# A change to a kernel

A Trainium2 kernel in raw Bass. Each change is traced through the code before it is run; then its result is given, and at the end why.

## The inputs

From the reference program:

~~~python
D_MODEL = 1024
BATCH = 1
SEQ = 256
DEPTH = 2
DEC_BATCH = 8
DEC_SEQ = 4
PAST_LEN = 2048
PAGE_SIZE = 128
MLA_HEADS = 8
Q_LORA = 384
KV_LORA = 256
NOPE_DIM = 64
ROPE_DIM = 32
V_DIM = 64
ROPE_BASE = 10000.0
Q_BLOCK = 128
SSM_HEADS = 8
SSM_HEAD_DIM = 64
SSM_INNER = SSM_HEADS * SSM_HEAD_DIM
SSM_GROUPS = 2
SSM_STATE = 128
SSM_CONV = 4
SSM_CONV_DIM = SSM_INNER + 2 * SSM_GROUPS * SSM_STATE
SSD_CHUNK = 128
MIX_AB_IN = Q_LORA + KV_LORA + ROPE_DIM + SSM_INNER + SSM_CONV_DIM + SSM_HEADS
MIX_AB_OUT = MLA_HEADS * V_DIM + SSM_INNER
CONF_CH = D_MODEL
CONF_K = 31
N_EXPERTS = 16
N_GROUPS = 4
TOP_K = 2
D_EXPERT = 256
DN_ALPHA = (2 * DEPTH) ** 0.25
DN_BETA = (8 * DEPTH) ** -0.25
EPS = 1e-6
kernel_name = 'hybrid_mla_ssd_conformer_moe_step'
~~~

The reference program's inputs, by name, type and shape:

~~~text
x_prompt: float32 [1, 256, 1024]
x_sample: float32 [8, 4, 1024]
cache_ckv: float32 [1, 160, 128, 256]
cache_kpe: float32 [1, 160, 128, 32]
state_ssm: float32 [1, 8, 8, 64, 128]
state_ssm_conv: float32 [1, 8, 3, 1024]
state_conf_conv: float32 [1, 8, 30, 1024]
page_table: int32 [8, 16]
w_in_ab: float32 [1, 1024, 2216]
g_q_norm: float32 [1, 384]
g_kv_norm: float32 [1, 256]
w_uq: float32 [1, 384, 8, 96]
w_uk: float32 [1, 256, 8, 64]
w_uv: float32 [1, 256, 8, 64]
ssm_conv_w: float32 [1, 4, 1024]
ssm_conv_b: float32 [1, 1024]
ssm_dt_bias: float32 [1, 8]
ssm_a_log: float32 [1, 8]
ssm_d: float32 [1, 8]
ssm_norm_g: float32 [1, 512]
w_out_ab: float32 [1, 1024, 1024]
conf_w_in: float32 [1, 1024, 2048]
conf_b_in: float32 [1, 2048]
conf_dw_w: float32 [1, 31, 1024]
conf_dw_b: float32 [1, 1024]
conf_norm_g: float32 [1, 1024]
conf_norm_b: float32 [1, 1024]
conf_w_out: float32 [1, 1024, 1024]
conf_b_out: float32 [1, 1024]
ln_mix_g: float32 [2, 1024]
ln_mix_b: float32 [2, 1024]
ln_ffn_g: float32 [2, 1024]
ln_ffn_b: float32 [2, 1024]
w_router: float32 [1024, 16]
router_bias: float32 [16]
moe_w_gate: float32 [2, 16, 1024, 256]
moe_w_up: float32 [2, 16, 1024, 256]
moe_w_down: float32 [2, 16, 256, 1024]
~~~

## The kernel

This version passes the check below. Parts that the changes do not touch are left out, as marked.

~~~python
from contextlib import ExitStack
import numpy as np
import concourse.bass as bass
from concourse import mybir
F32 = mybir.dt.float32
I32 = mybir.dt.int32
ALU = mybir.AluOpType
ACT = mybir.ActivationFunctionType
AX = mybir.AxisListType.X
P = 128
D = 1024
KC = D // P
SEQ = 256
NB, NS = 8, 4
T = SEQ + NB * NS
TILES = ((0, 128), (128, 128), (256, 32))
H = 8
QL, R, E_PE, VD = 384, 256, 32, 64
NSTATE = 128
NP = 16
NEG = -1.0e30
# ... lines 22 to 24 left out
NE = 16
CAP = 64
MAX_EXTRA = 8
SLOT_ROWS = (NE + MAX_EXTRA) * CAP
NOBODY = 1 << 20
KW = 31
HIST = KW - 1
# ... lines 32 to 38 stand in the diff
        cols[name] = (at, at + w)
        at += w
    return cols, at
CONST, NCONST = const_layout()
def constants():
    c = np.zeros((P, NCONST), np.float32)
    i = np.arange(P)
    def put(name, value):
        a, b = CONST[name]
        value = np.asarray(value, np.float32)
        c[:value.shape[0], a:b] = value.reshape(value.shape[0], b - a)
# ... lines 50 to 56 left out
    same = (k[:, None] // NS) == (k[None, :] // NS)
# ... lines 58 to 63 left out
    for g in range(2):
        ok = ((k[None, :] // NS) == (4 * g + row_b[:, None])) & ((k[None, :] % NS) <= row_s[:, None])
        new[:, g] = np.where(ok, 0.0, NEG)
    put("mask_new", new)
# ... lines 68 to 70 left out
    inv = np.float32(10000.0) ** (-np.arange(16, dtype=np.float32) / np.float32(16))
    ang = pos.astype(np.float32)[:, :, None] * inv[None, None, :]
# ... lines 73 to 80 stand in the diff
    put("eps", np.full((P, 1), EPS))
    put("item_thr", np.broadcast_to(np.tile(np.arange(1, 5) * CAP, NE), (P, 64)))
    put("item_k", np.broadcast_to(np.arange(MAX_EXTRA), (P, MAX_EXTRA)))
    return c
def param_layout():
    widths = [("g_q", 3), ("conv_w", 32), ("conv_b", 8), ("g_y", 4), ("d_skip", 4), ("dt_bias", 8),
              ("a_log", 8), ("b_in", 16), ("dw_w", 8 * KW), ("dw_b", 8), ("gn", 8), ("bn", 8),
# ... lines 88 to 94 left out
class Chain:
    def __init__(self, engine, sem):
        self.engine, self.sem, self.count = engine, sem, 0
    def step(self, instruction):
        self.count += 1
        instruction.then_inc(self.sem, 1)
        self.engine.wait_ge(self.sem, self.count)
def hybrid_trunk(nc, a, o):
    ctx = ExitStack()
    with ctx:
        def sb(name, cols, dt=F32):
            return ctx.enter_context(nc.sbuf_tensor(name, [P, cols], dt))
        def sem(name):
            return ctx.enter_context(nc.semaphore(name))
        ps = [ctx.enter_context(nc.psum_tensor(f"bank{i}", [P, 512], F32)) for i in range(8)]
        X = sb("x_tok", 3 * D)[:].rearrange("p (t d) -> p t d", t=3)
# ... lines 111 to 115 left out
        slot_t = sb("slots", 3 * 6144)
        M = sb("mixer", 24472)
        small = sb("small", 640)
        ints = sb("ints", 64, I32)
        def cst(name, rows=P):
            lo, hi = CONST[name]
            return C[0:rows, lo:hi]
        def prm(name):
            lo, hi = PARAM[name]
            return PM[:, lo:hi]
# ... lines 126 to 132 left out
        ident, ones = cst("ident"), cst("ones")
# ... lines 134 to 170 left out
        S = at(M, 0, 2080)
# ... lines 172 to 186 left out
        ld_const, ld_x, ld_xT, ld_wtok, ld_wq, ld_hist = map(sem, (
            "ld_const", "ld_x", "ld_xT", "ld_wtok", "ld_wq", "ld_hist"))
        ld_h0, ld_wout, ld_rows = map(sem, ("ld_h0", "ld_wout", "ld_rows"))
        ring_ld = [sem(f"ring_ld{i}") for i in range(4)]
        zeroed, tok_mm, tok_kept, piece_mm, hq_kept, ch_kept = map(sem, (
            "zeroed", "tok_mm", "tok_kept", "piece_mm", "hq_kept", "ch_kept"))
        sq_ready, sum_mm, std_ready, hq_ready, kv_ready, kvT_mm, kvT_kept = map(sem, (
            "sq_ready", "sum_mm", "std_ready", "hq_ready", "kv_ready", "kvT_mm", "kvT_kept"))
        conv_ready, xb_ready, dt_z, dt_ln, dtA_ready = map(sem, (
            "conv_ready", "xb_ready", "dt_z", "dt_ln", "dtA_ready"))
        acs_kept, row_mm, seg_ready, decay_ready, e_ready = map(sem, (
            "acs_kept", "row_mm", "seg_ready", "decay_ready", "e_ready"))
        xs_mm, dx_ready, bt_mm, bt_kept, bm_ready, cb_mm, m_ready = map(sem, (
            "xs_mm", "dx_ready", "bt_mm", "bt_kept", "bm_ready", "cb_mm", "m_ready"))
        ydiag_mm, state_mm, h1_ready, yoff_mm, h2_ready, sstate_mm, sstate_kept = map(sem, (
            "ydiag_mm", "state_mm", "h1_ready", "yoff_mm", "h2_ready", "sstate_mm", "sstate_kept"))
        y_gated, y_ready = map(sem, ("y_gated", "y_ready"))
        stored = sem("stored")
        dve_step, act_step, pool_step = map(sem, ("dve_step", "act_step", "pool_step"))
        n_stored = [0]
        eps = cst("eps")
        qn_mm, q_kept, kvT_act, qa_mm, qa_act, qa_dve, qpT_mm, qpT_kept = map(sem, (
            "qn_mm", "q_kept", "kvT_act", "qa_mm", "qa_act", "qa_dve", "qpT_mm", "qpT_kept"))
        pscore_mm, pmax_ready, pexp_ready, prob_ready, probT_mm, probT_kept, po_mm, po_kept = map(sem, (
            "pscore_mm", "pmax_ready", "pexp_ready", "prob_ready", "probT_mm", "probT_kept", "po_mm",
            "po_kept"))
        s_mm, s_kept, s_new, s_max, s_exp, sT_mm, sT_kept, so_mm, so_kept, soT_mm, soT_kept = map(sem, (
            "s_mm", "s_kept", "s_new", "s_max", "s_exp", "sT_mm", "sT_kept", "so_mm", "so_kept", "soT_mm", "soT_kept"))
        slot_ld = [sem(f"slot_ld{n}") for n in range(6)]
        kv_ld = ring_ld + slot_ld[0:4]
        v_used, omla_mm, cat_kept, h2_stored, h0_stored, ckv_stored, conv_stored, ld_pages = map(sem, (
# ... lines 218 to 254 left out
        def products_attention(pe):
# ... lines 256 to 289 left out
            def prompt_scores(h):
# ... lines 291 to 293 left out
                for lo, q0, n in ((0, 0, P), (P, P, SEQ)):
# ... lines 295 to 297 left out
                    nc.tensor.matmul(b[:, lo + n - P:lo + n], ident, cst("mask_q"), start=False, stop=False,
                                     skip_group_check=True)
# ... lines 300 to 345 left out
            for g in range(2):
# ... lines 347 to 386 left out
                for m, c in enumerate(V_ORDER[g]):
                    for pg in range(2):
                        for j in range(4):
                            mm = nc.tensor.matmul(ps[4][32 * j:32 * j + 32, 0:R], PT[:, 2 * c + pg, 32 * j:32 * j + 32],
                                                  PAGES[c][:, j, pg, 0:R], start=(m == 0 and pg == 0), stop=False,
                                                  skip_group_check=True)
# ... lines 393 to 488 left out
        def dve_attention(dve, steps):
# ... lines 490 to 535 left out
            for g in range(2):
# ... lines 537 to 546 left out
                V.scalar_tensor_tensor(S[:, 2048:2080], ps[6][:, 0:32], SCALE,
                                       cst("mask_new")[:, 32 * g:32 * g + 32], ALU.mult, ALU.add).then_inc(s_new, 1)
# ... lines 549 to 560 left out
        out_mm, res_kept, ln_var, ln_std, ln_done, xt_mm, xt_kept = map(sem, (
            "out_mm", "res_kept", "ln_var", "ln_std", "ln_done", "xt_mm", "xt_kept"))
        x1_stored = sem("x1_stored")
        ln_norm = sem("ln_norm")
# ... lines 565 to 574 stand in the diff
        def ln_dve(dve, steps, s, t, nt):
            V = nc.vector
            st = LNS[0:nt, 20 * t:20 * t + 12].rearrange("p (a b) -> p a b", a=2)
            mv, rs = LNS[0:nt, 20 * t + 12:20 * t + 14], LNS[0:nt, 20 * t + 14:20 * t + 15]
            x = X[0:nt, t, :]
            for n in range(2):
                op = V.bn_stats(st[:, n, :], X[0:nt, t, n * 512:(n + 1) * 512])
# ... lines 582 to 594 left out
        def ln_act(act, s, t):
            nt = TILES[t][1]
            act.wait_ge(ln_var, 3 * s + t + 1)
            nc.scalar.activation(LNS[0:nt, 20 * t + 14:20 * t + 15], LNS[0:nt, 20 * t + 13:20 * t + 14], ACT.Sqrt,
                                 bias=cst("eps", nt)).then_inc(ln_std, 1)
        def ln_pool(pool, s, dst=None, done=None):
            G = nc.gpsimd
            pool.wait_ge(ld_rows, 32 * (s + 1))
            for t, (t0, nt) in enumerate(TILES):
                if t < 2:
                    pool.wait_ge(ln_norm, 3 * s + t + 1)
                    G.tensor_tensor(X[0:nt, t, :], X[0:nt, t, :], ROWS[0:nt, 0, :], ALU.mult).then_inc(pool_step, 1)
                    pool.wait_ge(pool_step, 2 * s + t + 1)
                    G.tensor_tensor(X[0:nt, t, :], X[0:nt, t, :], ROWS[0:nt, 1, :], ALU.add).then_inc(ln_done, 1)
                if dst is not None:
                    ln_finished(pool, s, t)
                    pool.dma_start(dst[t0:t0 + nt], X[0:nt, t, :]).then_inc(done, 16)
# ... lines 612 to 632 left out
        RT = M[:, 7936:9216]
        XG = at(M, 9216, 2, D)
        GY = at(M, 12184, 3, 2, D)
        XGT = at(xT_t, 0, 2, KC, 2 * CAP)
        yd = nc.dram_tensor("expert_rows", (SLOT_ROWS, D), F32).ap()
        xd = [nc.dram_tensor(f"x_rows{l}", (T, D), F32).ap() for l in range(2)]
        slots = [nc.dram_tensor(f"slot_tokens{l}", (SLOT_ROWS, 1), I32).ap() for l in range(2)]
        TID, DI = ints[:, 0:3], ints[:, 3:9]
        IDX, IDXX = ints[:, 9:17], ints[0:CAP, 17:17 + MAX_EXTRA]
        XE, XN = ints[:, 25:25 + MAX_EXTRA], ints[:, 33:35]
        tables_ready = sem("tables_ready")
        logit_mm, logit_exp, pick_ready, rank_mm, dest_ready, tok_scattered, xg_zero = map(sem, (
# ... lines 645 to 653 stand in the diff
                       "hs_ready": ("act", 3, 1), "ht_kept": ("act", 3, 2), "ys_kept": ("act", 3, 3),
                       "xgt_kept": ("dve", 2, 1), "hh_ready": ("dve", 2, 2)}
        def wait_extra(eng, l, step, i):
            who, n, k = EXTRA_STEPS[step]
            eng.wait_ge(EX[l][who], i * n + k)
# ... lines 659 to 665 left out
            return w_slot(15) if u else w_slot(5)
        def weights(w):
# ... lines 668 to 674 stand in the diff
                with eng.If(n_extra > 1):
                    body(1, 1)
                    with eng.Fori(1, MAX_EXTRA // 2) as q:
                        for u in range(2):
                            with eng.If(q * 2 + u < n_extra):
# ... lines 680 to 682 left out
        def loads_moe(sp, l):
# ... lines 684 to 710 left out
            for n in range(NW, NE):
                sp.wait_ge(y_mm, 16 * l + n - NW + 1)
                load(l, n)
            def body(i, u):
                e = sp.value_load(XE[0:1, bass.ds(i, 1)], min_val=0, max_val=NE - 1)
                sp.wait_ge(y_mm, 16 * l + (16 if u else 12))
# ... lines 717 to 731 left out
        def down(pe, w, b):
            _, wd = weights(w)
            for h in range(2):
                for n in range(2):
                    mm = nc.tensor.matmul(ps[6 + b][64 * n:64 * n + 64, :], HT[:, b, h * 64:h * 64 + 64],
                                          wd[:, h, n * 512:(n + 1) * 512], start=(h == 0), stop=(h == 1),
                                          skip_group_check=True)
            return mm
        def router_products(pe, l, t):
# ... lines 741 to 743 left out
            wr = prm("w_router").rearrange("p (k e) -> p k e", k=KC)
# ... lines 745 to 747 left out
            if t == 2:
                mm.then_inc(logit_mm, 1)
# ... lines 750 to 763 stand in the diff
                if N:
                    pe.wait_ge(xgt_kept, N // 2)
                gathered_transposes(pe, xb).then_inc(xT_mm, 1)
            def second_half(n):
                N, b = 16 * l + n, n % 2
                pe.wait_ge(hh_ready, N + 1)
                if N >= 2:
                    pe.wait_ge(ht_kept, N - 1)
                nc.tensor.transpose(ps[4 + b][:, 0:P], HH[:, b, :], ident).then_inc(ht_mm, 1)
                pe.wait_ge(ht_kept, N + 1)
                if N >= 2:
                    pe.wait_ge(ys_kept, N - 1)
                down(pe, w_slot(n), b).then_inc(y_mm, 1)
            transposes(0)
            for n in range(NE):
                N = 16 * l + n
                pe.wait_ge(w_ld[n % NW], w_loaded(l, n))
                pe.wait_ge(xgt_kept, N // 2 + 1)
                if N >= 2:
                    pe.wait_ge(hh_ready, N - 1)
                gate_up(pe, w_slot(n), n // 2 % 2, n % 2).then_inc(gu_mm, 1)
# ... lines 785 to 789 left out
            pe.wait_ge(ys_kept, 16 * (l + 1))
            def extra(i, u):
# ... lines 792 to 795 left out
                wait_extra(pe, l, "xgt_kept", i)
                gate_up(pe, x_slot(u), 0, 0).then_inc(x["pe"], 1)
                wait_extra(pe, l, "hh_ready", i)
                nc.tensor.transpose(ps[4][:, 0:P], HH[:, 0, :], ident).then_inc(x["pe"], 1)
                wait_extra(pe, l, "ht_kept", i)
                down(pe, x_slot(u), 0).then_inc(x["pe"], 1)
            each_extra(pe, l, extra)
        def act_moe(act, steps, l):
# ... lines 804 to 818 left out
            def second_half(n):
                N, b = 16 * l + n, n % 2
                act.wait_ge(ht_mm, N + 1)
                if N >= 2:
                    act.wait_ge(y_mm, N - 1)
                keep_ht(b).then_inc(ht_kept, 1)
                act.wait_ge(y_mm, N + 1)
                if N >= 2:
                    act.wait_ge(ystore[b], N // 2 * 32)
                keep_y(b, b).then_inc(ys_kept, 1)
                act.wait_ge(ys_kept, N + 1)
                store_y(n * CAP, b, ystore[b])
            act.wait_ge(tok_scattered, 96 * (l + 1))
            act.dma_start(IDX, slots[l][0:NE * CAP].rearrange("(n p) o -> p (n o)", p=P),
                          allow_slow_non_contiguous=True).then_inc(idx_ld, 16)
            act.dma_start(IDXX, slots[l][NE * CAP:].rearrange("(n p) o -> p (n o)", p=CAP),
                          allow_slow_non_contiguous=True).then_inc(idx_ld, 16)
            for n in range(NE):
                N = 16 * l + n
                act.wait_ge(gu_mm, N + 1)
                if N >= 2:
                    act.wait_ge(hh_ready, N - 1)
                silu(n % 2).then_inc(hs_ready, 1)
# ... lines 842 to 844 left out
            def extra(i, u):
                x = EX[l]
                wait_extra(act, l, "gu_mm", i)
                silu(0).then_inc(x["act"], 1)
                wait_extra(act, l, "ht_mm", i)
                keep_ht(0).then_inc(x["act"], 1)
                wait_extra(act, l, "y_mm", i)
# ... lines 852 to 854 left out
                wait_extra(act, l, "ys_kept", i)
                store_y(i * CAP + NE * CAP, u, x[f"ystore{u}"])
            act.wait_ge(ystore[0], 256 * (l + 1))
            act.wait_ge(ystore[1], 256 * (l + 1))
            each_extra(act, l, extra)
        def dve_moe(dve, steps, l):
# ... lines 861 to 873 stand in the diff
            dve.wait_ge(logit_exp, l + 1)
# ... lines 875 to 914 stand in the diff
            V.tensor_tensor(three[:, 4, :], three[:, 1, :], three[:, 3, :], ALU.mult)
            V.tensor_tensor(three[:, 5, :], three[:, 2, :], three[:, 3, :], ALU.mult)
            dve.wait_ge(rank_mm, l + 1)
            FL = RT[:, 600:664].rearrange("p (e j) -> p e j", e=NE)
            EXT, CUM, BASE = RT[:, 664:680], RT[:, 680:696], RT[:, 696:712]
            steps.step(V.tensor_tensor(FL, ps[7][:, 48:64].unsqueeze(2).to_broadcast([P, NE, 4]),
                                       cst("item_thr").rearrange("p (e j) -> p e j", e=NE), ALU.is_gt))
# ... lines 922 to 946 stand in the diff
                op = V.tensor_scalar(X[0:nt, t, :], X[0:nt, t, :], ALPHA, None, ALU.mult)
            steps.step(op)
# ... lines 949 to 954 left out
            def keep(n):
                N = 16 * l + n
                dve.wait_ge(xT_mm, N // 2 + 1)
                if N >= 4:
                    dve.wait_ge(gu_mm, N - 2)
                keep_xgt(n // 2 % 2).then_inc(xgt_kept, 1)
            keep(0)
            for n in range(NE):
# ... lines 963 to 965 left out
                dve.wait_ge(hs_ready, N + 1)
                if N >= 2:
                    dve.wait_ge(ht_mm, N - 1)
                gate(n % 2).then_inc(hh_ready, 1)
            def extra(i, u):
                x = EX[l]
                wait_extra(dve, l, "xT_mm", i)
                keep_xgt(0).then_inc(x["dve"], 1)
                wait_extra(dve, l, "hs_ready", i)
# ... lines 975 to 997 stand in the diff
                        ap=DI[0:nt, 2 * t + k:2 * t + k + 1], axis=0), in_=TID[0:nt, t:t + 1], in_offset=None
                        ).then_inc(tok_scattered, 16)
            pool.wait_ge(tok_scattered, 96 * (l + 1))
            pool.wait_ge(idx_ld, 32 * (l + 1))
            pool.wait_ge(x1_stored, 48 * (l + 1))
            def gather(b, rows, idx, done):
                pool.indirect_dma_start(out=XG[0:rows, b, :], out_offset=None, in_=xd[l],
                                        in_offset=bass.IndirectOffsetOnAxis(ap=idx, axis=0),
                                        bounds_check=T - 1, oob_is_err=False).then_inc(done, 16)
            for n in range(NE // 2):
# ... lines 1008 to 1013 stand in the diff
                with pool.If(n_extra > i):
                    if i:
                        pool.wait_ge(x["gat"], 16 * i)
                    if i < 2:
                        pool.wait_ge(xT_mm, 8 * l + 7 + i)
# ... lines 1019 to 1026 left out
            pool.wait_ge(ystore[1], 256 * (l + 1))
            for t, (t0, nt) in enumerate(TILES):
# ... lines 1029 to 1035 stand in the diff
                pe.wait_ge(ld_wout, 16)
# ... lines 1037 to 1046 stand in the diff
            router_products(pe, l, 1)
            router_products(pe, l, 2)
# ... lines 1049 to 1056 left out
        def dve_layer_out(dve, steps, l):
# ... lines 1058 to 1062 left out
            for t, (t0, nt) in enumerate(TILES):
                dve.wait_ge(out_mm, 3 * l + t + 1)
                for n in range(2):
                    xv = X[0:nt, t, n * 512:(n + 1) * 512]
# ... lines 1067 to 1069 left out
                if l:
                    steps.step(V.tensor_tensor(X[0:nt, t, :], X[0:nt, t, :], BOUT[0:nt], ALU.add))
# ... lines 1072 to 1081 stand in the diff
                ln_pool(pool, 1)
            else:
                ln_pool(pool, 3, o["y"], stored)
                n_stored[0] += 3
        CWO = at(M, 0, KC, D)
        VP = at(M, 8192, KC, HIST + SEQ)
# ... lines 1088 to 1094 stand in the diff
        MU, RC = M[:, 22528:22816], M[:, 22816:23104]
        BOUT = M[:, 23104:24128]
        SG = at(M, 17264, 2, T)
        diag_ready, tap_mm, prod_ready = sem("diag_ready"), sem("tap_mm"), sem("prod_ready")
# ... lines 1099 to 1105 stand in the diff
                    sp.wait_ge(zeroed, 3)
                    sp.dma_start(VS[:, :, 0:HIST, :], a["conf_hist"]).then_inc(ld_hist, 16)
# ... lines 1108 to 1116 left out
        def products_conformer(pe):
# ... lines 1118 to 1129 left out
            for k in range(KC):
                pe.wait_ge(diag_ready, k + 1)
                for j in range(PE_TAPS):
                    tap = KW - PE_TAPS + j
                    mm = nc.tensor.matmul(ps[4 + k // 2][:, k % 2 * SEQ:(k % 2 + 1) * SEQ], DIAG[:, k % 2, j, :],
# ... lines 1135 to 1146 stand in the diff
        def act_conformer(act, steps):
            bi = prm("b_in")
            dw = prm("dw_w").rearrange("p (c k) -> p c k", k=KW)
            def diagonals(k):
                for j in range(PE_TAPS):
                    tap = KW - PE_TAPS + j
# ... lines 1153 to 1162 left out
            for k in range(KC):
                if k >= 2:
# ... lines 1165 to 1176 stand in the diff
            V = nc.vector
            bi = prm("b_in")
            dw = prm("dw_w").rearrange("p (c k) -> p c k", k=KW)
            dve.wait_ge(zeroed, 3)
            dve.wait_ge(ld_hist, 32)
            def glu(k):
                dve.wait_ge(sig_ready, k + 1)
                b = ps[(2 * k) % 8]
                V.scalar_tensor_tensor(VP[:, k, HIST:], b[:, 0:SEQ], bi[:, k:k + 1], SG[:, k % 2, 0:SEQ], ALU.add, ALU.mult)
# ... lines 1186 to 1191 stand in the diff
                    return V.tensor_scalar(cp, VP[:, k, 0:SEQ], dw[:, k, 0:1], prm("dw_b")[:, k:k + 1], ALU.mult, ALU.add)
                return V.scalar_tensor_tensor(cp, VP[:, k, j:j + SEQ], dw[:, k, j:j + 1], cp, ALU.mult, ALU.add)
            glu(0)
            glu(1)
            for k in range(0, KC, 2):
                dve.wait_ge(v_ready, k + 2)
                for j in range(KW - PE_TAPS):
                    for c in (k, k + 1):
                        if j:
                            dve.wait_ge(dve_step, steps.count - 1)
                        steps.count += 1
# ... lines 1203 to 1228 stand in the diff
            G.memset(VP[:, :, 0:HIST], 0.0).then_inc(zeroed, 1)
            pool.wait_ge(ld_hist, 32)
            pool.wait_ge(glu_mm, 16)
            pool.wait_ge(v_ready, 8)
# ... lines 1233 to 1239 stand in the diff
                op.then_inc(prod_ready, 1)
            store(o["cconv_p"], VP[:, :, SEQ:SEQ + HIST], conv_stored)
# ... lines 1242 to 1244 left out
        def _(sp):
# ... lines 1246 to 1251 left out
            sp.wait_ge(zeroed, 1)
# ... lines 1253 to 1257 left out
            for t, (t0, nt) in enumerate(TILES):
                sp.dma_start(X[0:nt, t, :], a["x"][t0:t0 + nt]).then_inc(ld_x, 16)
# ... lines 1260 to 1265 left out
        def _(pe):
# ... lines 1267 to 1273 left out
            def latents():
                pe.wait_ge(sq_ready, 6)
# ... lines 1276 to 1311 left out
            for h in range(H):
# ... lines 1313 to 1318 left out
                nc.tensor.matmul(ps[h % 4][:, SEQ:T], DTA[0:32, 2, h:h + 1].to_broadcast([32, P]),
                                 cst("tri_s", 32), start=True, stop=True).then_inc(row_mm, 1)
# ... lines 1321 to 1368 left out
            pe.wait_ge(sq_ready, 7)
# ... lines 1370 to 1388 left out
        def _(act):
            steps = Chain(act, act_step)
            act.wait_ge(ld_const, 32)
            act.wait_ge(zeroed, 1)
            for t, (t0, nt) in enumerate(TILES):
                act.wait_ge(tok_kept, 3)
                op = nc.scalar.activation(T1[0:nt, t, 0:R], TK[0:nt, t, 0:R], ACT.Square, accum_out=SS[0:nt, t:t + 1])
                op.then_inc(sq_ready, 1)
            for k in range(3):
                act.wait_ge(hq_kept, k + 1)
                nc.scalar.activation(SQ[:, k, :], HQ[:, k, :], ACT.Square).then_inc(sq_ready, 1)
            act.wait_ge(sq_ready, 3)
# ... lines 1401 to 1437 left out
            nc.scalar.activation(SQ, Y, ACT.Square).then_inc(sq_ready, 1)
# ... lines 1439 to 1447 left out
        def _(dve):
            steps = Chain(dve, dve_step)
            V = nc.vector
            dve.wait_ge(zeroed, 1)
# ... lines 1452 to 1481 left out
            V.tensor_tensor(DTAM[0:32], DTA[0:32, 2, :].unsqueeze(1).to_broadcast([32, NB, 8]),
                            cst("bmask", 32).unsqueeze(2).to_broadcast([32, NB, 8]), ALU.mult).then_inc(dtA_ready, 1)
# ... lines 1484 to 1513 left out
            V.tensor_tensor(TOE[0:32, 16:24], ACS[0:32, 104:112], ACS[0:32, 96:104], ALU.subtract).then_inc(acs_kept, 1)
            for h in range(H):
# ... lines 1516 to 1519 left out
                V.scalar_tensor_tensor(L[0:32, h, SEQ:T], ps[h % 4][0:32, SEQ:T], ACS[0:32, 96 + h:97 + h],
                                       cst("mask_ssd_s", 32), ALU.subtract, ALU.add).then_inc(seg_ready, 1)
# ... lines 1522 to 1574 left out
        def _(pool):
# ... lines 1576 to 1580 left out
            G.memset(TK[:, 2, :], 0.0).then_inc(zeroed, 1)
            pool.dma_start(pages[0:1, :], a["pages"]).then_inc(ld_pages, 16)
            def store(dst, src, done=None):
                if done is None:
                    n_stored[0] += 1
                pool.dma_start(dst, src).then_inc(stored if done is None else done, 16)
# ... lines 1587 to 1591 left out
            store(o["kpe_s"], KPE[0:32, 2, :])
            pool.wait_ge(ch_kept, 12)
# ... lines 1594 to 1599 stand in the diff
            pool.wait_ge(yoff_mm, 1)
            pool.wait_ge(decay_ready, 1)
            h0v = H0.rearrange("p b (h d) -> p (b h) d", d=64)
            G.tensor_tensor(h0v, h0v, DEC[:, 16:80].unsqueeze(2).to_broadcast([P, 64, 64]), ALU.mult).then_inc(bm_ready, 1)
# ... lines 1604 to 1694 left out
~~~

## The check

Each version is built for the chip and then run in the instruction-level simulator with its race detector on. The run must end, and the outputs must be finite and agree with the reference within bounds. A version can fail by a data race, a semaphore race, a deadlock, NaN or inf, wrong values, a read of memory that it has not written, or a refusal by the build. The simulator fills memory that was never written with NaN and refuses most reads of bytes that still belong to an earlier tile.

## Change 1, to the kernel above

~~~diff
--- before.py
+++ after.py
@@ -32,7 +32,7 @@
 def const_layout():
     widths = [("ident", P), ("ones", P), ("tri", P), ("tri_strict", P), ("mask_ssd", P), ("mask_q", P),
               ("tri_s", 32), ("blk_s", 32), ("mask_ssd_s", 32), ("bmask", NB), ("mask_new", 64),
-              ("cos", 48), ("sin", 48), ("row_of", NE), ("prio16", NE), ("prio4", 4), ("valid", 3),
+              ("cos", 48), ("sin", 48), ("row_of", NE), ("base_of", NE), ("earlier", 16), ("later", 16), ("valid", 3),
               ("eps", 1), ("item_thr", 64), ("item_k", MAX_EXTRA)]
     at, cols = 0, {}
     for name, w in widths:
@@ -73,8 +73,10 @@
     put("cos", np.cos(ang))
     put("sin", np.sin(ang))
     put("row_of", np.broadcast_to(np.arange(NE) * CAP, (P, NE)))
-    put("prio16", np.broadcast_to(NE - np.arange(NE), (P, NE)))
-    put("prio4", np.broadcast_to(4 - np.arange(4), (P, 4)))
+    put("base_of", np.broadcast_to((NE - 1) * CAP - np.arange(NE) * CAP, (P, NE)))
+    four = np.arange(4)
+    put("earlier", np.broadcast_to((four[None, :] < four[:, None]).reshape(-1), (P, 16)))
+    put("later", np.broadcast_to((four[None, :] >= four[:, None]).reshape(-1), (P, 16)))
     valid = np.ones((P, 3))
     valid[32:, 2] = 0
     put("valid", valid)
@@ -565,10 +567,12 @@
         LNS = small[:, 512:572]
         def ln_finished(eng, s, t):
             eng.wait_ge(*((ln_norm, 3 * s + 3) if t == 2 else (ln_done, 2 * s + t + 1)))
-        def out_projection(pe, l, lhs, w, t):
+        def out_projection(pe, l, lhs, w, t, ready=None):
             t0, nt = TILES[t]
             for n in range(2):
                 for k in range(KC):
+                    if ready is not None and n == 0:
+                        pe.wait_ge(ready, k + 1)
                     mm = nc.tensor.matmul(ps[2 * t + n][0:nt, :], lhs[:, k, t0:t0 + nt],
                                           w[:, k, n * 512:(n + 1) * 512], start=(k == 0), stop=(k == KC - 1))
             mm.then_inc(out_mm, 1)
@@ -645,9 +649,9 @@
             "logit_mm", "logit_exp", "pick_ready", "rank_mm", "dest_ready", "tok_scattered", "xg_zero"))
         w_ld = slot_ld
         gat, ystore = [sem("gat0"), sem("gat1")], [sem("ystore0"), sem("ystore1")]
-        idx_ld, xT_mm, xgt_kept, gu_mm, hs_ready, hh_ready, ht_mm, ht_kept, y_mm, ys_kept, gy_ld = map(sem, (
-            "idx_ld", "xT_mm", "xgt_kept", "gu_mm", "hs_ready", "hh_ready", "ht_mm", "ht_kept", "y_mm", "ys_kept",
-            "gy_ld"))
+        gy_t = [sem(f"gy_t{t}") for t in range(3)]
+        idx_ld, xT_mm, xgt_kept, gu_mm, hs_ready, hh_ready, ht_mm, ht_kept, y_mm, ys_kept = map(sem, (
+            "idx_ld", "xT_mm", "xgt_kept", "gu_mm", "hs_ready", "hh_ready", "ht_mm", "ht_kept", "y_mm", "ys_kept"))
         EX = [{k: sem(f"extra{l}_{k}") for k in ("w_ld0", "w_ld1", "gat", "pe", "act", "dve", "ystore0", "ystore1")}
               for l in range(2)]
         EXTRA_STEPS = {"xT_mm": ("pe", 4, 1), "gu_mm": ("pe", 4, 2), "ht_mm": ("pe", 4, 3), "y_mm": ("pe", 4, 4),
@@ -668,7 +672,7 @@
             return (w[:, 0:4096].rearrange("p (k h f) -> p k h f", k=KC, h=2),
                     w[:, 4096:6144].rearrange("p (h d) -> p h d", h=2))
         def each_extra(eng, l, body):
-            eng.wait_ge(dest_ready, l + 1)
+            eng.wait_ge(dest_ready, 2 * l + 2)
             n_extra = eng.value_load(XN[0:1, l:l + 1], min_val=0, max_val=MAX_EXTRA)
             with eng.If(n_extra > 0):
                 body(0, 0)
@@ -750,14 +754,16 @@
         def products_moe(pe, l):
             pe.wait_ge(pick_ready, l + 1)
             picks = RT[:, 0:48].rearrange("p (t e) -> p t e", t=3)
-            for t in range(3):
-                for u in range(t + 1):
-                    nc.tensor.matmul(ps[7][:, t * NE:(t + 1) * NE], cst("tri_strict") if u == t else ones,
-                                     picks[:, u, :], start=(u == 0), stop=(u == t))
             for u in range(3):
-                mm = nc.tensor.matmul(ps[7][:, 48:64], ones, picks[:, u, :], start=(u == 0), stop=(u == 2))
+                nc.tensor.matmul(ps[7][:, (u + 1) * NE:64].rearrange("p (t e) -> p t e", e=NE), ones,
+                                 picks[:, u, :].unsqueeze(1).to_broadcast([P, 3 - u, NE]), start=(u == 0), stop=False,
+                                 skip_group_check=True)
+            nc.tensor.matmul(ps[7][:, 0:NE], cst("tri_strict"), picks[:, 0, :], start=True, stop=True,
+                             skip_group_check=True)
+            mm = nc.tensor.matmul(ps[7][:, NE:48], cst("tri_strict"), RT[:, NE:48], start=False, stop=True,
+                                  skip_group_check=True)
             mm.then_inc(rank_mm, 1)
-            pe.wait_ge(dest_ready, l + 1)
+            pe.wait_ge(dest_ready, 2 * l + 2)
             def transposes(n):
                 N, xb = 16 * l + n, n // 2 % 2
                 pe.wait_ge(gat[xb], 16 * (N // 4 + 1))
@@ -861,13 +867,25 @@
             V = nc.vector
             t3 = lambda off, n=NE: RT[:, off:off + 3 * n].rearrange("p (t e) -> p t e", t=3)
             M12, EXPL, PR, SEL = t3(0), t3(48), t3(96), t3(144)
-            O1, O2, W16, SM = t3(192), t3(240), t3(288), t3(336)
-            four = RT[:, 384:384 + 8 * 12].rearrange("p (n g) -> p n g", n=8)
+            O1, O2, W16, PLACE = t3(192), t3(240), t3(288), t3(336)
+            G12, GPLACE, GSUM = RT[:, 384:396], RT[:, 396:408], RT[:, 408:420]
             three = RT[:, 480:480 + 8 * 3].rearrange("p (n t) -> p n t", n=8)
-            G12 = RT[:, 504:516].rearrange("p (t g) -> p t g", t=3)
             RK_ = t3(520)
             D12 = RT[:, 568:574].rearrange("p (t k) -> p t k", t=3)
-            big = lambda x: x.unsqueeze(2)
+            W32 = RT[:, 424:472].rearrange("p (t e) -> p t e", t=3)
+            four = lambda v: v.rearrange("p t (g m) -> p (t g) m", m=4)
+            def places(v, out, n):
+                gt, ge = (RT[:, 840 + 192 * i:840 + 192 * i + 16 * n].rearrange("p (g a b) -> p g a b", a=4, b=4)
+                          for i in range(2))
+                this, other = v.unsqueeze(3).to_broadcast([P, n, 4, 4]), v.unsqueeze(2).to_broadcast([P, n, 4, 4])
+                V.tensor_tensor(gt, other, this, ALU.is_gt)
+                steps.step(V.tensor_tensor(ge, other, this, ALU.is_ge))
+                for x, mask in ((gt, "later"), (ge, "earlier")):
+                    x = x.rearrange("p g a b -> p g (a b)")
+                    op = V.tensor_tensor(x, x, cst(mask).unsqueeze(1).to_broadcast([P, n, 16]), ALU.mult)
+                steps.step(op)
+                steps.step(V.tensor_tensor(gt, gt, ge, ALU.add))
+                steps.step(V.tensor_reduce(out, gt.rearrange("p g a b -> p (g a) b"), AX, ALU.add))
             if l:
                 dve.wait_ge(conv_stored, 64)
             V.memset(EXPL, 0.0).then_inc(xg_zero, 1)
@@ -875,40 +893,21 @@
             steps.step(V.tensor_scalar(PR, EXPL, 1.0, None, ALU.add))
             steps.step(V.reciprocal(PR, PR))
             steps.step(V.tensor_tensor(SEL, PR, prm("r_bias").unsqueeze(1).to_broadcast([P, 3, NE]), ALU.add))
-            s4 = SEL.rearrange("p t (g m) -> p (t g) m", m=4)
-            V.tensor_tensor(four[:, 0, :], s4[:, :, 0], s4[:, :, 1], ALU.max)
-            V.tensor_tensor(four[:, 1, :], s4[:, :, 0], s4[:, :, 1], ALU.min)
-            V.tensor_tensor(four[:, 2, :], s4[:, :, 2], s4[:, :, 3], ALU.max)
-            steps.step(V.tensor_tensor(four[:, 3, :], s4[:, :, 2], s4[:, :, 3], ALU.min))
-            V.tensor_tensor(four[:, 4, :], four[:, 0, :], four[:, 2, :], ALU.max)
-            V.tensor_tensor(four[:, 5, :], four[:, 0, :], four[:, 2, :], ALU.min)
-            steps.step(V.tensor_tensor(four[:, 6, :], four[:, 1, :], four[:, 3, :], ALU.max))
-            steps.step(V.tensor_tensor(four[:, 5, :], four[:, 5, :], four[:, 6, :], ALU.max))
-            steps.step(V.tensor_tensor(four[:, 7, :], four[:, 4, :], four[:, 5, :], ALU.add))
-            def first_largest(values, out, prio, n, tmp, tmp3):
-                steps.step(V.tensor_reduce(tmp3, values, AX, ALU.max))
-                steps.step(V.tensor_tensor(tmp, values, big(tmp3).to_broadcast([P, 3, n]), ALU.is_equal))
-                steps.step(V.tensor_tensor(tmp, tmp, prio.unsqueeze(1).to_broadcast([P, 3, n]), ALU.mult))
-                steps.step(V.tensor_reduce(tmp3, tmp, AX, ALU.max))
-                steps.step(V.tensor_tensor(out, tmp, big(tmp3).to_broadcast([P, 3, n]), ALU.is_equal))
-            grp = four[:, 7, :].rearrange("p (t g) -> p t g", t=3)
-            tmp4 = four[:, 0, :].rearrange("p (t g) -> p t g", t=3)
-            first_largest(grp, G12, cst("prio4"), 4, tmp4, three[:, 0, :])
-            gflat = G12.rearrange("p t g -> p (t g)")
-            steps.step(V.tensor_scalar(four[:, 1, :], gflat, 1.0, -NEG, ALU.subtract, ALU.mult))
-            smv = SM.rearrange("p t (g m) -> p (t g) m", m=4)
-            steps.step(V.tensor_tensor(smv, s4, gflat.unsqueeze(2).to_broadcast([P, 12, 4]), ALU.mult))
-            steps.step(V.tensor_tensor(smv, smv, four[:, 1, :].unsqueeze(2).to_broadcast([P, 12, 4]), ALU.add))
-            first_largest(SM, O1, cst("prio16"), NE, W16, three[:, 0, :])
-            steps.step(V.scalar_tensor_tensor(SM, O1, 2 * NEG, SM, ALU.mult, ALU.add))
-            first_largest(SM, O2, cst("prio16"), NE, W16, three[:, 0, :])
-            valid = cst("valid").unsqueeze(2).to_broadcast([P, 3, NE])
-            V.tensor_tensor(O1, O1, valid, ALU.mult)
-            steps.step(V.tensor_tensor(O2, O2, valid, ALU.mult))
-            V.tensor_tensor(M12, O1, O2, ALU.add).then_inc(pick_ready, 1)
-            for k, o_ in enumerate((O1, O2)):
-                steps.step(V.tensor_tensor(W16, PR, o_, ALU.mult))
-                steps.step(V.tensor_reduce(three[:, 1 + k, :], W16, AX, ALU.add))
+            places(four(SEL), PLACE.rearrange("p t e -> p (t e)"), 12)
+            steps.step(V.scalar_tensor_tensor(W16, PLACE, 2.0, SEL, ALU.is_lt, ALU.mult))
+            steps.step(V.tensor_reduce(GSUM, four(W16), AX, ALU.add))
+            places(GSUM.rearrange("p (t g) -> p t g", t=3), GPLACE, 3)
+            steps.step(V.scalar_tensor_tensor(G12.rearrange("p (t g) -> p t g", t=3),
+                                              GPLACE.rearrange("p (t g) -> p t g", t=3), 0.0,
+                                              cst("valid").unsqueeze(2).to_broadcast([P, 3, 4]), ALU.is_equal, ALU.mult))
+            chosen = G12.unsqueeze(2).to_broadcast([P, 12, 4])
+            V.scalar_tensor_tensor(four(M12), four(PLACE), 2.0, chosen, ALU.is_lt, ALU.mult).then_inc(pick_ready, 1)
+            V.scalar_tensor_tensor(four(O1), four(PLACE), 0.0, chosen, ALU.is_equal, ALU.mult)
+            steps.step(V.scalar_tensor_tensor(four(O2), four(PLACE), 1.0, chosen, ALU.is_equal, ALU.mult))
+            V.tensor_tensor(W16, PR, O1, ALU.mult)
+            steps.step(V.tensor_tensor(W32, PR, O2, ALU.mult))
+            V.tensor_reduce(three[:, 1, :], W16, AX, ALU.add)
+            steps.step(V.tensor_reduce(three[:, 2, :], W32, AX, ALU.add))
             steps.step(V.tensor_tensor(three[:, 3, :], three[:, 1, :], three[:, 2, :], ALU.add))
             steps.step(V.tensor_scalar(three[:, 3, :], three[:, 3, :], 1e-30, None, ALU.max))
             steps.step(V.reciprocal(three[:, 3, :], three[:, 3, :]))
@@ -922,25 +921,25 @@
             steps.step(V.tensor_reduce(EXT, FL, AX, ALU.add))
             steps.step(V.tensor_tensor_scan(CUM, EXT, EXT, 0.0, ALU.add, ALU.bypass))
             V.tensor_copy(XN[0:1, l:l + 1], CUM[0:1, 15:16])
+            rank = ps[7][:, 0:48].rearrange("p (t e) -> p t e", t=3)
+            V.tensor_tensor(RK_, rank, cst("row_of").unsqueeze(1).to_broadcast([P, 3, NE]), ALU.add)
             steps.step(V.tensor_tensor(BASE, CUM, EXT, ALU.subtract))
-            steps.step(V.tensor_scalar(BASE, BASE, float(CAP), float((NE - 1) * CAP), ALU.mult, ALU.add))
-            steps.step(V.tensor_tensor(BASE, BASE, cst("row_of"), ALU.subtract))
-            rank = ps[7][:, 0:48].rearrange("p (t e) -> p t e", t=3)
+            steps.step(V.scalar_tensor_tensor(BASE, BASE, float(CAP), cst("base_of"), ALU.mult, ALU.add))
             steps.step(V.scalar_tensor_tensor(W16, rank, float(CAP), BASE.unsqueeze(1).to_broadcast([P, 3, NE]),
                                               ALU.is_ge, ALU.mult))
-            steps.step(V.tensor_tensor(W16, W16, cst("row_of").unsqueeze(1).to_broadcast([P, 3, NE]), ALU.add))
-            steps.step(V.tensor_tensor(RK_, rank, W16, ALU.add))
-            for k, o_ in enumerate((O1, O2)):
-                steps.step(V.tensor_tensor(W16, RK_, o_, ALU.mult))
-                steps.step(V.tensor_reduce(D12[:, :, k], W16, AX, ALU.add))
-            steps.step(V.tensor_copy(DI.rearrange("p (t k) -> p t k", t=3), D12))
+            steps.step(V.tensor_tensor(RK_, RK_, W16, ALU.add))
+            V.tensor_tensor(W16, RK_, O1, ALU.mult)
+            steps.step(V.tensor_tensor(W32, RK_, O2, ALU.mult))
+            V.tensor_reduce(D12[:, :, 0], W16, AX, ALU.add)
+            steps.step(V.tensor_reduce(D12[:, :, 1], W32, AX, ALU.add))
+            V.tensor_copy(DI.rearrange("p (t k) -> p t k", t=3), D12).then_inc(dest_ready, 1)
             ended = RT[0:1, 712:712 + MAX_EXTRA * NE].rearrange("p (i e) -> p i e", i=MAX_EXTRA)
             out8 = RT[0:1, 1264:1272]
             steps.step(V.tensor_tensor(ended, CUM[0:1].unsqueeze(1).to_broadcast([1, MAX_EXTRA, NE]),
                                        cst("item_k", 1).unsqueeze(2).to_broadcast([1, MAX_EXTRA, NE]), ALU.is_le))
             steps.step(V.tensor_reduce(out8, ended, AX, ALU.add))
             V.tensor_copy(XE[0:1], out8).then_inc(dest_ready, 1)
-            dve.wait_ge(dest_ready, l + 1)
+            dve.wait_ge(dest_ready, 2 * l + 2)
             for t, (t0, nt) in enumerate(TILES):
                 dve.wait_ge(x1_stored, 48 * (l + 1))
                 dve.wait_ge(xt_kept, 6 * l + 3)
@@ -975,23 +974,31 @@
                 gate(0).then_inc(x["dve"], 1)
             each_extra(dve, l, extra)
             for t, (t0, nt) in enumerate(TILES):
-                dve.wait_ge(gy_ld, 96 * (l + 1))
+                dve.wait_ge(gy_t[t], 32 * (l + 1))
                 for k in range(2):
                     op = V.scalar_tensor_tensor(X[0:nt, t, :], GY[0:nt, t, k, :], three[0:nt, 4 + k, t:t + 1], X[0:nt, t, :],
                                                 ALU.mult, ALU.add)
                     steps.step(op)
                 ln_dve(dve, steps, 2 * l + 1, t, nt)
+        ZERO_ROWS = P - 32
+        CLEARS = range(NE * CAP, SLOT_ROWS, ZERO_ROWS)
+        N_TABLES = 3 + len(CLEARS)
+        def fill_tables(pool):
+            for n in range(2):
+                pool.dma_start(slots[n], a["nobody"]).then_inc(tables_ready, 16)
+            pool.dma_start(TID, a["token_ids"]).then_inc(tables_ready, 16)
+            pool.wait_ge(zeroed, 1)
+            for row in CLEARS:
+                n = min(ZERO_ROWS, SLOT_ROWS - row)
+                pool.dma_start(yd[row:row + n], X[32:32 + n, 2, :]).then_inc(tables_ready, 16)
         def pool_moe(pool, l):
             G = nc.gpsimd
             pool.wait_ge(out_mm, 3 * (l + 1))
             if l == 0:
                 G.memset(XG, 0.0).then_inc(zeroed, 1)
-                pool.wait_ge(zeroed, 2)
-                for n in range(4):
-                    pool.dma_start(yd[NE * CAP + n * P:NE * CAP + (n + 1) * P], XG[:, n % 2, :]).then_inc(tables_ready, 16)
-                pool.wait_ge(tables_ready, 112)
-            pool.wait_ge(tables_ready, 112)
-            pool.wait_ge(dest_ready, l + 1)
+            pool.wait_ge(zeroed, 2)
+            pool.wait_ge(tables_ready, 16 * N_TABLES)
+            pool.wait_ge(dest_ready, 2 * l + 1)
             for t, (t0, nt) in enumerate(TILES):
                 for k in range(2):
                     pool.indirect_dma_start(out=slots[l], out_offset=bass.IndirectOffsetOnAxis(
@@ -1008,6 +1015,7 @@
                 if n >= 2:
                     pool.wait_ge(xT_mm, 8 * l + n - 1)
                 gather(n % 2, P, IDX[:, n:n + 1], gat[n % 2])
+            pool.wait_ge(dest_ready, 2 * l + 2)
             n_extra = pool.value_load(XN[0:1, l:l + 1], min_val=0, max_val=MAX_EXTRA)
             x = EX[l]
             def extras_from(i):
@@ -1029,7 +1037,7 @@
                 for k in range(2):
                     pool.indirect_dma_start(out=GY[0:nt, t, k, :], out_offset=None, in_=yd,
                                             in_offset=bass.IndirectOffsetOnAxis(
-                                                ap=DI[0:nt, 2 * t + k:2 * t + k + 1], axis=0)).then_inc(gy_ld, 16)
+                                                ap=DI[0:nt, 2 * t + k:2 * t + k + 1], axis=0)).then_inc(gy_t[t], 16)
         def products_layer_out(pe, l):
             if l == 0:
                 pe.wait_ge(cat_kept, 4)
@@ -1037,10 +1045,9 @@
                 pe.wait_ge(y_ready, 1)
                 lhs, w = CAT, WOUT
             else:
-                pe.wait_ge(cn_ready, 8)
                 pe.wait_ge(ld_wout, 48)
                 lhs, w = CV, CWO
-            out_projection(pe, l, lhs, w, 0)
+            out_projection(pe, l, lhs, w, 0, cn_ready if l else None)
             out_projection(pe, l, lhs, w, 1)
             router_products(pe, l, 0)
             out_projection(pe, l, lhs, w, 2)
@@ -1072,10 +1079,6 @@
                 ln_dve(dve, steps, 2 * l, t, nt)
             dve_moe(dve, steps, l)
         def pool_layer_out(pool, store, l):
-            if l == 0:
-                for n in range(2):
-                    pool.dma_start(slots[n], a["nobody"]).then_inc(tables_ready, 16)
-                pool.dma_start(TID, a["token_ids"]).then_inc(tables_ready, 16)
             ln_pool(pool, 2 * l, xd[l], x1_stored)
             pool_moe(pool, l)
             if l == 0:
@@ -1088,7 +1091,7 @@
         VS = at(M, 10480, KC, HIST + NS, NB)
         CV = at(M, 12656, KC, T)
         CQ = at(M, 14960, KC, T)
-        PE_TAPS = 9
+        PE_TAPS = 7
         DIAG = at(M, 14960, 2, PE_TAPS, P)
         PROD = at(M, 18432, 4, NB, NS, KW)
         CW = at(M, 18432, 4, KC, P)
@@ -1099,7 +1102,8 @@
         glu_mm, sig_ready, v_ready, dw_ready, mean_kept, cn_ready = map(sem, (
             "glu_mm", "sig_ready", "v_ready", "dw_ready", "mean_kept", "cn_ready"))
         def loads_conformer(sp):
-            sp.wait_ge(gy_ld, 96)
+            for t in range(3):
+                sp.wait_ge(gy_t[t], 32)
             for n in range(16):
                 if n == 4:
                     sp.wait_ge(ln_norm, 6)
@@ -1135,12 +1139,12 @@
                                           VP[:, k, tap:tap + SEQ], start=(j == 0), stop=(j == PE_TAPS - 1),
                                           skip_group_check=True)
                 mm.then_inc(tap_mm, 1)
-            pe.wait_ge(dw_ready, 2 * KC + 1)
             for k in range(KC):
+                pe.wait_ge(dw_ready, KC + 2 + k)
                 mm = nc.tensor.matmul(ps[0][:, 0:T], ones, CV[:, k, :], start=(k == 0), stop=(k == KC - 1))
             mm.then_inc(sum_mm, 1)
-            pe.wait_ge(sq_ready, 8)
             for k in range(KC):
+                pe.wait_ge(sq_ready, 8 + k // 2)
                 mm = nc.tensor.matmul(ps[1][:, 0:T], ones, CQ[:, k, :], start=(k == 0), stop=(k == KC - 1))
             mm.then_inc(sum_mm, 1)
             pe.wait_ge(std_ready, 4)
@@ -1165,12 +1169,13 @@
                     act.wait_ge(tap_mm, k - 1)
                 diagonals(k)
             act.wait_ge(tap_mm, KC)
-            act.wait_ge(mean_kept, 1)
-            nc.scalar.activation(CQ, CV, ACT.Square).then_inc(sq_ready, 1)
+            for q in range(KC // 2):
+                act.wait_ge(mean_kept, q + 1)
+                nc.scalar.activation(CQ[:, 2 * q:2 * q + 2], CV[:, 2 * q:2 * q + 2], ACT.Square).then_inc(sq_ready, 1)
             act.wait_ge(sum_mm, 4)
             nc.scalar.activation(RC, ps[1][:, 0:T], ACT.Sqrt, bias=eps, scale=1.0 / D).then_inc(std_ready, 1)
-            act.wait_ge(mean_kept, 2)
             for k in range(8):
+                act.wait_ge(mean_kept, KC // 2 + k // 2 + 1)
                 nc.scalar.activation(CV[:, k, :], CV[:, k, :], ACT.Silu, bias=prm("bn")[:, k:k + 1],
                                      scale=prm("gn")[:, k:k + 1]).then_inc(cn_ready, 1)
         def dve_conformer(dve, steps):
@@ -1186,6 +1191,10 @@
                 V.scalar_tensor_tensor(VS[:, k, HIST:, :], b[:, SEQ:T].rearrange("p (b s) -> p s b", s=NS), bi[:, k:k + 1],
                                        SG[:, k % 2, SEQ:T].rearrange("p (b s) -> p s b", s=NS), ALU.add, ALU.mult
                                        ).then_inc(v_ready, 1)
+            def sample_sum(k):
+                dve.wait_ge(prod_ready, k + 1)
+                V.tensor_reduce(CV[:, k, SEQ:T], PROD[:, k % 4].rearrange("p b s j -> p (b s) j"), AX, ALU.add
+                                ).then_inc(dw_ready, 1)
             def tap(k, j):
                 cp = CV[:, k, 0:SEQ]
                 if j == 0:
@@ -1203,26 +1212,32 @@
                         tap(c, j).then_inc(dve_step, 1)
                     if j in (5, 14) and k + 2 < KC:
                         glu(k + 2 + (j == 14))
+                    if k + 2 == KC and j in (10, 13, 16, 19):
+                        sample_sum((j - 10) // 3)
+            for k in range(4, KC):
+                sample_sum(k)
+            dve.wait_ge(dw_ready, KC)
+            V.tensor_tensor(CV[:, :, SEQ:T], CV[:, :, SEQ:T], prm("dw_b").unsqueeze(2).to_broadcast([P, KC, T - SEQ]),
+                            ALU.add).then_inc(dw_ready, 1)
             dve.wait_ge(dve_step, steps.count)
             for k in range(KC):
                 dve.wait_ge(tap_mm, 2 * (k // 2) + 2)
                 cp = CV[:, k, 0:SEQ]
                 V.tensor_tensor(cp, cp, ps[4 + k // 2][:, k % 2 * SEQ:(k % 2 + 1) * SEQ], ALU.add).then_inc(dw_ready, 1)
-            for k in range(KC):
-                dve.wait_ge(prod_ready, k + 1)
-                V.tensor_reduce(CV[:, k, SEQ:T], PROD[:, k % 4].rearrange("p b s j -> p (b s) j"), AX, ALU.add
-                                ).then_inc(dw_ready, 1)
-            dve.wait_ge(dw_ready, 2 * KC)
-            V.tensor_tensor(CV[:, :, SEQ:T], CV[:, :, SEQ:T], prm("dw_b").unsqueeze(2).to_broadcast([P, KC, T - SEQ]),
-                            ALU.add).then_inc(dw_ready, 1)
-            dve.wait_ge(dw_ready, 2 * KC + 1)
             dve.wait_ge(sum_mm, 3)
             steps.step(V.tensor_scalar(MU, ps[0][:, 0:T], 1.0 / D, None, ALU.mult))
-            V.tensor_tensor(CV, CV, MU.unsqueeze(1).to_broadcast([P, KC, T]), ALU.subtract).then_inc(mean_kept, 1)
+            dve.wait_ge(dw_ready, 2 * KC + 1)
+            pair = lambda q: CV[:, 2 * q:2 * q + 2]
+            for q in range(KC // 2):
+                V.tensor_tensor(pair(q), pair(q), MU.unsqueeze(1).to_broadcast([P, 2, T]), ALU.subtract
+                                ).then_inc(mean_kept, 1)
             dve.wait_ge(std_ready, 4)
             steps.step(V.reciprocal(RC, RC))
-            dve.wait_ge(mean_kept, 1)
-            V.tensor_tensor(CV, CV, RC.unsqueeze(1).to_broadcast([P, KC, T]), ALU.mult).then_inc(mean_kept, 1)
+            dve.wait_ge(mean_kept, KC // 2)
+            dve.wait_ge(sq_ready, 11)
+            for q in range(KC // 2):
+                V.tensor_tensor(pair(q), pair(q), RC.unsqueeze(1).to_broadcast([P, 2, T]), ALU.mult
+                                ).then_inc(mean_kept, 1)
         def pool_conformer(pool, store):
             G = nc.gpsimd
             pool.wait_ge(ln_norm, 6)
@@ -1233,7 +1248,7 @@
             dw = prm("dw_w").rearrange("p (c k) -> p c k", k=KW)
             for k in range(KC):
                 if k >= 4:
-                    pool.wait_ge(dw_ready, KC + k - 3)
+                    pool.wait_ge(dw_ready, k - 3)
                 for s in range(NS):
                     op = G.tensor_tensor(PROD[:, k % 4, :, s, :], VS[:, k, s:s + KW, :].rearrange("p j b -> p b j"),
                                          dw[:, k, :].unsqueeze(1).to_broadcast([P, NB, KW]), ALU.mult)
@@ -1594,6 +1609,7 @@
             pool.wait_ge(ld_hist, 16)
             store(o["sconv_p"], XP[:, :, SEQ:SEQ + 3], conv_stored)
             store(o["sconv_s"], XS[:, :, :, 4:7], conv_stored)
+            fill_tables(pool)
             pool.wait_ge(bt_kept, 3)
             G.tensor_tensor(BM[0:32], BTOK[0:32, 2, :].unsqueeze(1).to_broadcast([32, NB, 256]),
                             cst("bmask", 32).unsqueeze(2).to_broadcast([32, NB, 256]), ALU.mult).then_inc(bm_ready, 1)
~~~

### Trace

1. Hunks in order.
- Constants: `prio16`, `prio4` go; `base_of` (16), `earlier` (16), `later` (16) arrive.
- `out_projection` gains `ready`, a per-k wait.
- `gy_ld` becomes `gy_t[0..2]`.
- `each_extra` waits `dest_ready` at 2l+2.
- `products_moe`: new rank matmuls in `ps[7]` columns 0:64.
- `dve_moe`: `places` replaces `first_largest`, scratch in `RT[840:1224]`, `W32` at 424:472.
- Destinations: `RK_`, `BASE`, `D12` reordered, with a second `dest_ready` increment.
- `fill_tables` moves table filling early; `pool_moe` waits on 9 DMAs.
- Layer out: `cn_ready` waits move inside the projection.
- Conformer: `PE_TAPS` 7, sample sums earlier, `mean_kept` and `sq_ready` split in pairs.

2. Constants. `base_of` is 960 - 64e. The old code formed BASE\*64 + 960 and then subtracted `row_of` (64e). The new one forms BASE\*64 + base_of, which is the same value. No printed line still uses `prio16` or `prio4`.

3. Rank matmuls, issued in program order, all into bank 7 over 128 partitions.
- u=0: `(u + 1) * NE:64` is 16:64, three copies of picks 0, `start=True`. Bits of the bank clear, then 16:64 are set.
- u=1: 32:64, two copies of picks 1, `start=False`, which adds.
- u=2: 48:64, picks 2, which adds. Columns 48:64 hold the totals, 32:48 hold p0+p1, 16:32 hold p0.
- Next: `nc.tensor.matmul(ps[7][:, 0:NE], cst("tri_strict"), picks[:, 0, :], start=True, ...)` writes 0:16.
- Last: `ps[7][:, NE:48]`, tri_strict times picks 1 and 2, `start=False`, meant to add the within-tile rank to the earlier tiles' counts.

4. Does the fourth matmul's `start=True` leave the bits of 16:48 alone? The Trainium skill's PSUM page says a first matmul clears the written-bits of the whole 2 KiB bank over the quadrants it writes, whichever columns it writes; the data stays. The output covers 128 partitions, so all four quadrants are cleared. Afterwards only 0:16 have bits set. The fifth matmul, without the flag, finds the bits of 16:48 clear and overwrites. Columns 16:32 become tri·p1 alone, and 32:48 become tri·p2 alone. Columns 48:64 are not written again and keep the correct totals. `skip_group_check=True` silences the check on groups and does not keep the bits.

5. Effect. `RK_` is rank + row_of. A token of tile 1 that is the first of its tile at expert e should get the slot after all of tile 0's tokens at e, but gets rank 0. Tile 0's first token at e has rank 0 as well. With 256 + 32 tokens, two picks each and 16 experts, the mean load is 36 per expert, about 16 from each full tile, so collisions are unavoidable. Both tokens get the same DI row. The scatter to `slots[l]` keeps one token per row, and both tokens later gather that one row of `yd`, so one adds another token's expert output. All values stay finite. `n_extra` comes from columns 48:64 and stays right.

6. Could the collisions count as a data race first? The six scatters write `slots[l]` with no wait between them, in the old code also, there with distinct rows. Now rows repeat between DMAs. Whether the detector resolves runtime row indices is not shown. The wrong rank is certain in either case.

7. `places`. gt is `RT[840:1032]` and ge is 1032:1224 for n=12; `ended` stops at 840 and `out8` starts at 1264. Place of a is the count of b≥a with greater value plus b<a with greater or equal value, so ties go to the earlier index. In-place products follow the `ge` step, and the second product is stepped before the add. `W32` (424:472) sits between `GSUM` (ending 420) and `three` (480). The top-two group sum, G12 with `valid`, and O1/O2 by place 0 and 1 equal the old selection.

8. `dest_ready`. The DI copy raises it to 2l+1 and the XE copy to 2l+2. Pool scatters at 2l+1 and reads XN only after `pool.wait_ge(dest_ready, 2 * l + 2)`; XN was written before several stepped operations. The other readers use 2l+2. Order holds.

9. Tables. `CLEARS` is 1024, 1120, ..., 1504: six DMAs, the last of 32 rows. With 3 more, that is 9, matching `16 * N_TABLES`. The source `X[32:128, 2, :]` should be zeroed at the start; that memset is in left-out lines. Any slot row read is also written by an expert store. Act stores to `yd` come after `tok_scattered`, itself behind `tables_ready`.

10. `gy_t[t]` receives two DMAs per layer, so 32\*(l+1) is the full count. `loads_conformer` waits on all three.

11. Conformer counts. `dw_ready`: sample sums 1..8, bias 9, prompt adds 10..17. PE waits `KC + 2 + k` = 10..17. Pool at k=4 waits 1, the release of PROD slot 0; at k=7 it waits 4. DVE `sample_sum(0)` needs `prod_ready` 1, which pool gives once `v_ready` is 8, already issued before pair k=6. No cycle. DVE taps are j=0..23, so j=10, 13, 16, 19 all occur.

12. `sq_ready` is 7 before, then 8..11; PE waits 8 + k//2. `mean_kept` is 1..4 for the subtractions and 5..8 for the scalings; act waits 5..8. The scaling waits `sq_ready` 11, so the squares have read CV.

13. Projection at l=1, t=0 writes banks 0 and 1 after `cn_ready` 1. Bank 0 was read for MU and bank 1 by the Sqrt, both upstream of the first Silu. `cn_ready` reaches 8 before n=1 starts.

14. Weighing. One certain fault: the `start=True` on columns 0:16 comes between the counts in 16:48 and the matmul that should add to them, so ranks in tiles 1 and 2 lose the earlier tiles' counts. Token slots collide and expert outputs are mixed up, finite but wrong. A race report on the colliding scatter rows is a lesser possibility. The other hunks close. The forecast is wrong values.

Verdict before the run: it gives wrong values (chance of passing: 8 in 100).

### Result

The version failed with a data race.

~~~text
RaceCondition: Single-core race (core 0)
WRITE(slot_tokens0) without proper synchronization with prior op WRITE(slot_tokens0) that updates tok_scattered to 32, but this WRITE only waited on tok_scattered >= 0. Both are SDMA packets (numbered per (queue, engine) ring, over the whole run, in the order their producers registered them): prior is packet #24 on SWDGE queue 0 (qPoolDynamic) engine 0; current is packet #25 on SWDGE queue 0 (qPoolDynamic) engine 0: same ring (engine 0), but no packet from #24 up to (not including) #25 carries DMB or WB, and a bit on the later packet itself orders nothing before it. Remedy: DMB or WB on the ea [cut]
Prior Instruction I-8622 :  PL DMACopy out=[dt.int32@slot_tokens0_set:[[1, 1536], [1, 1]]] in=[dt.int32@ints_set:[[64, 128], [1, 1]], dt.int32@ints_set+4:[[64, 128], [1, 1]], R[Pool_last_index_8620]] queue=qPoolDynamic mode=Copy oob_is_err=True cce_op=AluOpType.bypass single_packet=False ant_dge_precooked=False  update:S[tok_scattered]+=16
Current Instruction I-8625 :  PL DMACopy out=[dt.int32@slot_tokens0_set:[[1, 1536], [1, 1]]] in=[dt.int32@ints_set+1:[[64, 128], [1, 1]], dt.int32@ints_set+5:[[64, 128], [1, 1]], R[Pool_last_index_8623]] queue=qPoolDynamic mode=Copy oob_is_err=True cce_op=AluOpType.bypass single_packet=False ant_dge_precooked=False  update:S[tok_scattered]+=16
~~~

## Trying a fix

Steps 4 and 5 found it: the fourth matmul's `start=True`. In the message, I-8622 scatters by `ints_set+4`, tile 0's second picks (`tok_scattered` 32), and I-8625 by `ints_set+5`, tile 1's first: unordered DMAs whose rows must be distinct. Step 6's lesser possibility is what was reported.

~~~diff
--- before.py
+++ after.py
@@ -759,5 +759,5 @@
                                  picks[:, u, :].unsqueeze(1).to_broadcast([P, 3 - u, NE]), start=(u == 0), stop=False,
                                  skip_group_check=True)
-            nc.tensor.matmul(ps[7][:, 0:NE], cst("tri_strict"), picks[:, 0, :], start=True, stop=True,
+            nc.tensor.matmul(ps[7][:, 0:NE], cst("tri_strict"), picks[:, 0, :], start=False, stop=True,
                              skip_group_check=True)
             mm = nc.tensor.matmul(ps[7][:, NE:48], cst("tri_strict"), RT[:, NE:48], start=False, stop=True,
~~~

The u=0 matmul clears the whole bank's written-bits, so columns 0:16 are still clear at the fourth matmul and are overwritten. The bits of 16:48 stay set, the fifth matmul adds, and every destination row is distinct again. No count or space changes. The remaining risk is a fault hidden behind this one: the left-out zeroing of `X[32:128, 2, :]`, or a left-out reader of a split semaphore. Chance of passing: 87 in 100.

The patched version passed the check.

The run confirms that one flag was the whole obstacle to passing; the version was not run on a chip. It cures the fault and gives up nothing: no wait is added. Widening the last product to columns 0:48, without the fourth matmul, would also serve (not run). "Step 6's lesser possibility" is step 14's phrase; step 6 only raises the question. The forecast's remaining risk was a guess at left-out lines.

## Why change 1 failed

The Trainium skill's PSUM page gives the deciding rule: a first matmul clears the written-bits of the whole bank over its quadrants and keeps the data, so a later product without the flag overwrites wherever the bit is still clear. Before the change each column group was finished before the next start, and the unordered scatters had distinct rows. A chip would lose the counts by the same rule, and each repeated row would keep only one of its tokens (not run).

The trace in hindsight. Steps 3 to 5 reach the cause. Step 6 stops short: "Whether the detector resolves runtime row indices is not shown." The false step is 14, which called the race a lesser possibility and forecast wrong values.

The printed code could narrow it. The six scatters into `slots[l]` have no wait between them in the passing kernel either, and all name the same tensor. A detector that took the whole tensor as the overlap would have refused that kernel, so it had to go by rows or not compare these writes at all. The failing run excludes the second reading, and the patched version passes with the scatters still unordered. Going by rows makes colliding rows a race at the scatter, before any output is compared.

Step 5's "unavoidable" is also too strong: a mean of 16 picks per expert from each full tile makes shared experts very likely, not forced; the report shows that rows did repeat in this run. No second fault showed in the patched version's run.

To carry over. When a change adds or reorders matmuls with `start=True` inside one PSUM bank, on the same quadrants, follow the written-bits of every column that a later `start=False` product must add to. If the result is an index for unordered scatters, check whether rows can now repeat, because the check can report that race before any output is compared.
